# A change to a kernel

A Trainium2 kernel in raw Bass. Each change is traced through the code before it is run; then its result is given, and at the end why.

## The inputs

From the reference program:

~~~python
D_MODEL = 1024
BATCH = 1
SEQ = 256
DEPTH = 2
CHUNK = 64
EPS = 1e-6
GMLP_BLOCK = 128
A_HEADS = 4
A_WIDTH = D_MODEL // 2
A_HEAD_DIM = A_WIDTH // A_HEADS
POOL_WINDOWS = (2, 4, 8, 16)
B_GROUPS = len(POOL_WINDOWS)
B_WIDTH = D_MODEL // 2
B_GROUP_DIM = B_WIDTH // B_GROUPS
AB_IN_WIDTH = 2 * A_WIDTH + B_WIDTH
AB_OUT_WIDTH = A_WIDTH + B_WIDTH
RWKV_HEAD_DIM = 64
RWKV_HEADS = D_MODEL // RWKV_HEAD_DIM
DECAY_RANK = max(32, round(1.8 * D_MODEL ** 0.5 / 32) * 32)
AAA_RANK = max(32, round(1.8 * D_MODEL ** 0.5 / 32) * 32)
MV_RANK = max(32, round(1.3 * D_MODEL ** 0.5 / 32) * 32)
GATE_RANK = max(32, round(0.6 * D_MODEL ** 0.8 / 32) * 32)
GN_EPS = 64e-5
FFN_HIDDEN = ((8 * D_MODEL // 3 + 255) // 256) * 256
N_EVEN = (DEPTH + 1) // 2
N_ODD = DEPTH // 2
DEPTH_2 = 1
CONV_DIM = 1024
CONV_KERNEL = 31
N_HEADS = 8
QK_NOPE_DIM = 128
QK_ROPE_DIM = 64
V_HEAD_DIM = 128
Q_LORA_RANK = 384
KV_LORA_RANK = 256
ROPE_THETA = 10000.0
Q_BLOCK = 128
N_BRANCHES = 2
def setup_inputs(seed=0):
    out = dict(first_inputs(seed))
    for name, value in second_inputs(seed + 1).items():
        if name != "x":
            out[name + "_2"] = value
    return out
def setup_inputs(seed=0):
    import zlib
    import numpy as np
    out = dict(_drawn_inputs(seed))
    spreads = {}
    factors = {'ffn_norm': 2.889,
     'final_norm': 2.98,
     'sgu_gain': 6.13,
     'rwkv_w1': 8.0,
     'rwkv_w2': 8.0,
     'rwkv_a0': 3.2,
     'rwkv_a1': 3.386,
     'rwkv_a2': 3.439,
     'rwkv_k_k': 3.658,
     'rwkv_ln_w': 3.125,
     'rwkv_ln_b': 6.662,
     'b_ada_2': 3.875,
     'g_pre_mix_2': 7.677,
     'g_post_mix_2': 28.172,
     'g_pre_mlp_2': 24.687,
     'g_post_mlp_2': 30.048,
     'conv_b_2': 64.0,
     'conv_norm_g_2': 44.976,
     'conv_norm_b_2': 200.0,
     'q_norm_g_2': 8.0,
     'kv_norm_g_2': 8.0}
    for name, (base, spread) in spreads.items():
        noise = np.random.default_rng([zlib.crc32(name.encode()), seed]).standard_normal(out[name].shape)
        drawn = base * np.exp(spread * noise) if base else spread * noise
        out[name] = __import__('jax').numpy.asarray(drawn.astype(out[name].dtype))
    for name, factor in factors.items():
        out[name] = (out[name] * factor).astype(out[name].dtype)
    return out
~~~

## The kernel

This version passes the check below. Parts that the changes do not touch are left out, as marked.

~~~python
from contextlib import ExitStack
import numpy as np
import concourse.bass as bass
from concourse import mybir
F32 = mybir.dt.float32
F32R = mybir.dt.float32r
I32 = mybir.dt.int32
ACT = mybir.ActivationFunctionType
ALU = mybir.AluOpType
AX_X = mybir.AxisListType.X
P = 128
D = 1024
SEQ = 256
NT = SEQ // P
# ... lines 15 to 21 left out
NMLP = DFF // FC
# ... lines 23 to 31 left out
QL, KL = 384, 256
CK = 31
SLOT = 2048
# ... lines 35 to 86 left out
SHARED = {
# ... lines 88 to 113 left out
    "pe_17": (("wkv.x2", 4), ("pre2.T", 4)),
    "act_1": (("mix0.sq", 1), ("wkv.t4c", 4), ("gn_sq", 4), ("pre2.std", 2)),
    "act_2": (("mix0.std", 1), ("wkv.t8a", 4), ("gn_std", 4), ("pre2.xh", 4)),
    "act_3": (("mix0.xh", 8), ("wkv.r2a", 4), ("rw.xh", 4), ("post2.sq", 4)),
    "act_4": (("u_ready", 2), ("ffn1.sq", 1), ("post2.std", 2)),
    "act_5": (("v_ready", 2), ("wkv.r4a", 4), ("ffn1.std", 1)),
    "act_6": (("v_std", 1), ("ffn1.xh", 8)),
# ... lines 121 to 127 stand in the diff
    "act_14": (("mix1.sq", 2), ("lat", 4)),
    "act_15": (("mix1.std", 2), ("u_put", 4)),
    "act_16": (("mix1.hA", 8), ("lat_std", 1)),
# ... lines 131 to 135 left out
    "act_22": (("kk_sq", 1), ("lat_n", 4), ("qraw", 2)),
# ... lines 137 to 139 left out
    "act_26": (("pc", 1), ("at.e", 16)),
    "act_27": (("wkv.ar", 4), ("at.xh", 8)),
    "act_28": (("wkv.x2c", 4), ("conv_pe", 1)),
# ... lines 143 to 149 stand in the diff
    "act_36": (("gate_out", 4), ("pre2.sq", 2)),
    "dve_1": (("mix0.ss", 1), ("wkv.y8", 4), ("y_gated", 4), ("post2.add", 4)),
    "dve_2": (("mix0.rs", 1), ("wkv.y1", 4), ("rw.xl", 8)),
    "dve_3": (("cols", 1), ("mix1.add", 4)),
    "dve_4": (("wst", 1), ("ffn1.ss", 1)),
    "dve_5": (("mix0.xl", 8), ("ffn1.rs", 1)),
    "dve_6": (("v_ss", 1), ("ffn1.xl", 8)),
    "dve_7": (("v_normed", 2), ("ffn1.add", 4)),
    "dve_8": (("ya", 8), ("pre.xD", 1)),
# ... lines 159 to 165 stand in the diff
    "dve_16": (("mix1.hT", 8), ("glu", 8)),
    "dve_17": (("mix1.hn", 4), ("gates", 4)),
    "dve_18": (("mixed", 3), ("fin.rs", 1), ("lat_rs", 1)),
# ... lines 169 to 197 left out
def B(name):
    return BASE.get(name, 0)
IN_ORDER = (1, 2, 0)
OUT_ORDER = ((1, 1), (0, 1), (0, 0), (1, 0))
O_ORDER = ((0, 0), (1, 0), (0, 1), (1, 1))
class Plan:
    def __init__(self):
        self.uses, self.loads, self.next = [0, 0, 0], [0, 0, 0], 2
        self.order, self.at = [], {}
        self.spared = [0, 0, 0]
    def block(self, name, width=SLOT, dmas=1, slot=None, spare=False):
        s = self.next if slot is None else slot
        self.next = (s + 1) % 3
        self.loads[s] += 16 * dmas
        self.at[name] = (s, self.uses[s], self.loads[s], width)
        self.uses[s] += 1
        self.spared[s] += spare
        self.order.append(name)
    def loop(self, name, uses, dmas):
        self.at[name] = (list(self.uses), list(self.loads))
        for s in range(3):
            self.uses[s] += uses[s]
            self.loads[s] += 16 * uses[s] * dmas[s]
        self.uses[0] += 1
        self.loads[0] += 16
        self.next = 1
        self.order.append(name)
def make_plan():
    p = Plan()
    for n in IN_ORDER:
        for k in range(2):
            p.block(("ab_in", n, k))
    for n, k in OUT_ORDER:
        p.block(("ab_out", n, k))
    p.loop("ffn0", [NFFN, NFFN, NFFN - 1], [2, 2, 1])
    for w in ("k", "r", "v"):
        for n in range(2):
            for k in range(2):
                p.block((w, n, k))
    for (n, k), s, dmas in zip(O_ORDER, (2, 0, 1, 2), (1, 4, 4, 1)):
        p.block(("o", n, k), slot=s, dmas=dmas)
# ... lines 239 to 261 left out
def build(nc, A, masks_d, pool_d, out):
    plan = make_plan()
    ctx = ExitStack()
    with ctx:
# ... lines 266 to 268 left out
        def S(name):
            name = HOME.get(name, name)
            if name not in sems:
                sems[name] = ctx.enter_context(nc.semaphore(name.replace(".", "_")))
            return sems[name]
        raw = sb("raw", [P, 3, SLOT])
# ... lines 275 to 277 left out
        wh, wh_plain = rounded("wh", [P, 3, SLOT])
        wl, wl_plain = rounded("wl", [P, 3, SLOT])
        h = sb("h", [P, NT, D])
        xh = sb("xh", [P, KT, SEQ], F32R)
        xl, xl_plain = rounded("xl", [P, KT, SEQ])
# ... lines 283 to 293 left out
        lowr = sb("lowr", [P, 4 * SEQ])
# ... lines 295 to 299 left out
        ps = ctx.enter_context(nc.psum_tensor("ps", [P, 8, 512], F32))
        def W(i, off=0, n=2048):
            return wide[:, i * 2048 + off:i * 2048 + off + n]
# ... lines 303 to 314 left out
        def col(name, i=0):
            return cols[:, ROWS[name] + i:ROWS[name] + i + 1]
# ... lines 317 to 330 left out
        modc = sm(48)
# ... lines 332 to 346 left out
        raw_loaded = [S(f"raw_loaded{i}") for i in range(3)]
        hi_ready = [S(f"hi_ready{i}") for i in range(3)]
        lo_ready = [S(f"lo_ready{i}") for i in range(3)]
        w_used = [S(f"w_used{i}") for i in range(3)]
        def f32(ap):
            return ap.bitcast(F32)
        def used(eng, name):
            s, use, _, _ = plan.at[name]
            eng.wait_ge(w_used[s], use + 1)
        def kblock(w, n0, n, k):
            return w[k * 512:(k + 1) * 512, n0:n0 + n].rearrange("(a p) n -> p a n", p=P)
# ... lines 358 to 360 left out
        SRC = {"ab_in": A["ab_w_in"][0], "ab_out": A["ab_w_out"][0], "k": A["rwkv_w_k"][0], "r": A["rwkv_w_r"][0],
               "v": A["rwkv_w_v"][0], "o": A["rwkv_w_o"][0], "attn_out": A["w_attn_out_2"][0],
               "conv_out": A["w_conv_out_2"][0], "out": A["w_out_2"][0]}
        def sources(name):
            s, _, _, width = plan.at[name]
            flat = raw[:, s, 0:width]
            what = name[0]
            if what == "glu":
                v = flat.rearrange("p (a n) -> p a n", a=4)
                n0 = name[1] * 256
                return [(kblock(w_in, n0, 256, name[2]), v[:, :, 0:256]),
                        (kblock(w_in, D + n0, 256, name[2]), v[:, :, 256:512])]
            if what == "lat":
                n0, n = (LAT0, QL) if name[1] == 0 else (LAT0 + QL, KL + ROPE)
                return [(kblock(w_in, n0, n, name[2]), flat.rearrange("p (a n) -> p a n", a=4))]
            if what == "gate":
                return [(kblock(w_in, GATE0 + name[1] * 512, 512, name[2]), flat.rearrange("p (a n) -> p a n", a=4))]
            if what == "uq":
                return [(A["w_uq_2"][0][:, name[1] * 384:(name[1] + 1) * 384].rearrange("(a p) n -> p a n", p=P),
                         flat.rearrange("p (a n) -> p a n", a=3))]
# ... lines 381 to 386 stand in the diff
        def _(sp):
            def load_block(name):
                s, use, _, _ = plan.at[name]
                if name == ("o",) + O_ORDER[0]:
                    recurrence_loads()
                if name[0] == "o" and name[1:] != O_ORDER[-1]:
                    return
                if name[0] == "o":
# ... lines 395 to 402 stand in the diff
                sp.dma_start(wl_plain[:, s * SLOT:(s + 1) * SLOT].rearrange("p (a n) -> p a n", a=4), kblock(SRC["o"], name[1] * 512, 512, name[2]))\
                  .then_inc(raw_loaded[s], 16)
            def in_pieces(name, g):
                s, use, _, _ = plan.at[name]
                sp.wait_ge(w_used[s], use)
                for a, step in enumerate(("wkv.gkv", "wkv.x4", "wkv.t2", "wkv.t4")):
                    sp.wait_ge(S(step), B(step) + g + 1)
                    r0, n0 = name[2] * 512 + a * P, name[1] * 512
                    sp.dma_start(wl_plain[:, s * SLOT + a * 512:s * SLOT + (a + 1) * 512], SRC["o"][r0:r0 + P, n0:n0 + 512])\
                      .then_inc(raw_loaded[s], 16)
# ... lines 413 to 424 left out
            def a_columns(groups):
# ... lines 426 to 429 left out
                for g in groups:
# ... lines 431 to 433 left out
                    for half in range(2):
                        for other in range(2):
                            src = half ^ other
                            sp.dma_start(ga[64 * half:64 * half + 64, src, :, 1, :],
                                         a_[64 * src:64 * src + 64, g % 2, g // 2, other, :, :]).then_inc(S(f"wkv.a{g % 2}"), 16)
# ... lines 439 to 451 left out
            def load_ffn(l):
                uses, _ = plan.at[f"ffn{l}"]
                gate, up, down = A["ffn_w_gate"][l], A["ffn_w_up"][l], A["ffn_w_down"][l]
                def load_gu(c):
                    n0 = c * FC if isinstance(c, int) else sp.snap(c * FC)
                    for k in range(2):
                        dst = raw[:, k, :].rearrange("p (a n) -> p a n", a=4)
# ... lines 459 to 481 left out
            def load_mlp():
                uses, _ = plan.at["mlp"]
                up, down = A["w_mlp_in_2"][0], A["w_mlp_out_2"][0]
                def load_up(s, c, use):
                    n0 = c * FC if isinstance(c, int) else sp.snap(c * FC)
                    sp.wait_ge(lo_ready[s], uses[s] + use)
                    sp.dma_start(raw[:, s, :].rearrange("p (a n) -> p a n", a=KT),
                                 up[:, bass.ds(n0, FC)].rearrange("(a p) n -> p a n", p=P)).then_inc(raw_loaded[s], 16)
                def load_down(c, s, use):
                    r0 = c * FC if isinstance(c, int) else sp.snap(c * FC)
                    sp.wait_ge(lo_ready[s], uses[s] + use)
                    sp.dma_start(raw[:, s, :].rearrange("p (a n) -> p a n", a=2),
                                 down[bass.ds(r0, FC), :].rearrange("(a p) n -> p a n", p=P)).then_inc(raw_loaded[s], 16)
# ... lines 495 to 503 left out
            sp.dma_start(h[:, :, :], A["x"][0].rearrange("(t p) n -> p t n", p=P)).then_inc(S("x_loaded"), 16)
            for name in plan.order[0:3]:
# ... lines 506 to 518 stand in the diff
                    load_mlp()
                else:
                    load_block(name)
# ... lines 522 to 531 left out
        def _(pool):
            nc.gpsimd.memset(ones[:, :], 1.0).then_inc(S("ones"), 1)
            pool.wait_ge(S("ones"), B("ones") + 1)
            nc.gpsimd.memset(lowr[64:65, 0:2 * SEQ], 1.0).then_inc(S("lowr_one"), 1)
# ... lines 536 to 580 left out
        def _(pe):
# ... lines 582 to 590 left out
            def arrive(name):
                s, use, _, _ = plan.at[name]
                pe.wait_ge(lo_ready[s], use + 1)
                return s
            def half(s, kts, outs, n, start, stop, j0=0):
                for t in range(NT):
                    for j, kt in enumerate(kts):
                        w = slice((j0 + j) * n, (j0 + j + 1) * n)
                        m = mm3(outs[t], xh[:, kt, tok(t)], xl[:, kt, tok(t)], wh[:, s, w], wl[:, s, w],
                                start and j == 0, stop and j == len(kts) - 1)
                return m
# ... lines 602 to 606 left out
            def linear(what, xname, n_chunks, xcount=0, n=512, free=None, after=None, by_tile=False, c0=0):
                for c in range(c0, n_chunks):
                    if free:
                        free(c)
                    o = [ps[:, 2 * t + c if by_tile else 2 * (c % 2) + t, 0:n] for t in range(NT)]
                    for k in range(2):
                        s = arrive((what, c, k))
                        if c == 0:
                            pe.wait_ge(S(xname), B(xname) + xcount + 4 * (k + 1))
                        half(s, range(4 * k, 4 * k + 4), o, n, k == 0, k == 1).then_inc(w_used[s], 1)
                        if after and (c, k) in after:
                            after[c, k]()
# ... lines 619 to 660 left out
            def ffn_loop(l, added):
                f = f"ffn{l}"
                uses, _ = plan.at[f]
# ... lines 664 to 700 left out
            def mlp_loop():
                uses, _ = plan.at["mlp"]
# ... lines 703 to 712 left out
                def body(c, s_next, use_next, before_last=False):
# ... lines 714 to 726 left out
                    down_part(2, 1, False).then_inc(w_used[2], 1)
                def first_body():
                    pe.wait_ge(S("pre2.xl"), B("pre2.xl") + 2)
                    up(0, 0, 0, range(0, 4))
                    up(1, 0, 0, range(0, 4))
                    pe.wait_ge(S("pre2.xl"), B("pre2.xl") + 4)
                    up(0, 0, 0, range(4, KT))
                    tile_transposes("pre2", 1)
                    up(1, 0, 0, range(4, KT))
                    spin(7, 6)
                    pe.wait_ge(S("pre2.xl"), B("pre2.xl") + 6)
                    up(0, 0, 1, range(0, 4))
                    pe.wait_ge(S("pre2.xl"), B("pre2.xl") + 8)
# ... lines 740 to 747 left out
                    down_part(2, 1, True).then_inc(w_used[2], 1)
# ... lines 749 to 754 left out
                pe.wait_ge(S("mlp.gl"), B("mlp.gl") + NMLP)
                pe.wait_ge(lo_ready[0], uses[0] + NMLP // 2 + 1)
                last_down("mlp")
# ... lines 758 to 764 stand in the diff
            turn(ps[:, 0, 0:P], W(6, 0, P))
            turn(ps[:, 0, P:P + 5], W(6, P, P)[0:5, :], 5).then_inc(S("cols_T"), 1)
            pe.wait_ge(S("x_loaded"), B("x_loaded") + 16)
            raw_transposes("mix0", range(4))
# ... lines 769 to 779 left out
            def in_product(c, k):
                s = arrive(("ab_in", c, k))
                o = [ps[:, in_bank[c] + t, :] for t in range(NT)]
# ... lines 783 to 791 stand in the diff
            pe.wait_ge(S("mix0.xl"), B("mix0.xl") + 8)
            in_product(1, 1)
            in_product(2, 0)
# ... lines 795 to 853 left out
            hT, xx = W3(0, KT), W3(1, KT)
            spin(7, 4)
            tile_transposes("mix1", 0)
            spin(7, 8)
            tile_transposes("mix1", 1)
# ... lines 859 to 924 left out
            def T(g, name, p, e, q, w=CH):
                half, slot = PLACE(name, p, e, q)
# ... lines 927 to 1214 left out
                tile_transposes("pre", 0)
# ... lines 1216 to 1219 left out
                tile_transposes("pre", 1)
# ... lines 1221 to 1287 left out
            ro = W(3, 0, 1280).rearrange("p (t n) -> p t n", t=NT)
# ... lines 1289 to 1376 left out
            sq = W3(5, KT)
            def conv_mean():
                pe.wait_ge(S("at.xl"), B("at.xl") + NH)
                pe.wait_ge(S("cv_sum"), B("cv_sum") + 1)
                pe.matmul(ps[:, 4, 0:SEQ], ones[:, :], sq[:, 0, :], start=True, stop=True).then_inc(S("cmean"), 1)
            def conv_var():
                pe.wait_ge(S("cv_sum"), B("cv_sum") + 2)
                pe.matmul(ps[:, 5, 0:SEQ], ones[:, :], sq[:, 0, :], start=True, stop=True).then_inc(S("cvar"), 1)
            ao_free(0)
            for c in range(2):
# ... lines 1387 to 1393 left out
                half(s, range(2, 4), o, 512, False, False, 2).then_inc(w_used[s], 1)
# ... lines 1395 to 1399 left out
                half(s, range(4, 8), o, 512, False, True).then_inc(w_used[s], 1)
            ym = W3(9, NT)
            def mixed_transposes(kps):
                pe.wait_ge(S("ymix"), B("ymix") + 2 * (kps[0] // 2 + 1))
                for kp in kps:
                    for j in range(2):
                        for t in range(NT):
# ... lines 1407 to 1413 stand in the diff
                hi, lo = spare[c] if k else (wh[:, s, :], wl[:, s, :])
                for j in range(4):
                    kt, w = 4 * k + j, slice(j * 512, (j + 1) * 512)
                    m = mm3(ps[:, 2 * t + c, :], xh[:, kt, tok(t)], xl[:, kt, tok(t)], hi[:, w], lo[:, w], kt == 0, kt == KT - 1)
# ... lines 1418 to 1422 left out
            out_part(1, 0, 1).then_inc(w_used[plan.at["out", 1, 0][0]], 1)
# ... lines 1424 to 1426 left out
            out_part(0, 0, 1).then_inc(w_used[plan.at["out", 0, 0][0]], 1)
            out_part(0, 1, 1).then_inc(S("out.t"), 1)
            tile_transposes("pre2", 0)
# ... lines 1430 to 1432 left out
        def _(act):
            n_chain = [0]
            def link(ins):
                ins.then_inc(S("act_chain"), 1)
                n_chain[0] += 1
                act.wait_ge(S("act_chain"), B("act_chain") + n_chain[0])
            def split_hi(s, use, loaded, width=SLOT, spared=0):
                act.wait_ge(raw_loaded[s], loaded)
                if not isinstance(use, int) or use > 0:
                    act.wait_ge(w_used[s], use - spared)
                if not isinstance(use, int):
                    act.wait_ge(raw_loaded[s], 16)
                act.activation(wh[:, s, 0:width], raw[:, s, 0:width], ACT.Copy).then_inc(hi_ready[s], 1)
# ... lines 1446 to 1465 left out
            def norm_hi(name, gain, base, dst=None, sem=".xh", kps=range(4)):
                for kp in kps:
                    act.wait_ge(S(name + ".T"), B(name + ".T") + kp + 1)
                    for j in range(2):
                        kt = 2 * kp + j
                        d = xh if dst is None else dst
                        act.activation(d[:, kt, :], ps[:, 4 + kp, j * SEQ:(j + 1) * SEQ], ACT.Identity,
                                       scale=col(gain, base + kt)).then_inc(S(name + sem), 1)
            def modulated(name, t, k, scale, shift, n):
                act.wait_ge(S(name + ".T"), B(name + ".T") + 2 * t + k + 1)
                for j in range(4):
                    kt = 4 * k + j
                    act.activation(hT_of[name][:, kt, t * P:(t + 1) * P], turned(name, t, k)[:, j, :], ACT.Identity,
                                   scale=scale[:, kt:kt + 1], bias=shift[:, kt:kt + 1]).then_inc(S(name + ".hA"), 1)
# ... lines 1480 to 1483 left out
            def spare_hi(n):
                s, _, loaded, _ = plan.at["out", n, 1]
                act.wait_ge(raw_loaded[s], loaded)
                act.activation(spare[n][0][:, :], raw[:, s, :], ACT.Copy).then_inc(hi_ready[s], 1)
            def split_in_place(name):
                s, use, loaded, _ = plan.at[name]
# ... lines 1490 to 1535 left out
            def mlp_loop():
                uses, loads = plan.at["mlp"]
                free = [n - m for n, m in zip(uses, plan.spared)]
                def up(s, use):
                    split_hi(s, uses[s] + use, loads[s] + 16 * use + 16, spared=plan.spared[s])
                def body(c, s, use, more):
                    if isinstance(c, int) and c == 0:
                        split_hi(2, uses[2], loads[2] + 16, spared=plan.spared[2])
                    act.wait_ge(w_used[s], free[s] + use + 1)
# ... lines 1545 to 1558 left out
                    if not last:
                        act.wait_ge(w_used[2], free[2] + c)
# ... lines 1561 to 1574 left out
            act.dma_start(masks[:, MHEAD:NMASK], masks_d[:, MHEAD:NMASK]).then_inc(S("more_masks"), 16)
            act.wait_ge(S("ones"), B("ones") + 1)
            act.activation(first, ones[:, 0:1], ACT.Identity)
# ... lines 1578 to 1586 stand in the diff
            act.wait_ge(S("masks"), B("masks") + 16)
            norm_std("mix0", "x_loaded", 16)
            split(("ab_in", 2, 1))
            act.wait_ge(S("mix0.rs"), B("mix0.rs") + 1)
# ... lines 1591 to 1593 left out
            for t in range(NT):
                act.activation(za[:, t, AW:D], ps[:, t, :], ACT.Gelu, scale=nrs["mix0"][:, t:t + 1]).then_inc(S("v_ready"), 1)
# ... lines 1596 to 1600 left out
            for t in range(NT):
                act.activation(zb[:, t, :], ps[:, 2 + t, :], ACT.Copy, scale=nrs["mix0"][:, t:t + 1]).then_inc(S("zb_ready"), 1)
            split(("ab_out", 1, 1), ("ab_out", 0, 1))
            used(act, ("ab_in", 0, 0))
            for b in range(2):
                act.wait_ge(S("yb_T"), B("yb_T") + b + 1)
                for j in range(2):
                    kt = 2 * b + j
                    act.activation(xh[:, kt, :], ps[:, 6 + b, j * SEQ:(j + 1) * SEQ], ACT.Identity,
                                   scale=col("pool_scale", kt)).then_inc(S("ab.yh"), 1)
            used(act, ("ab_in", 0, 1))
            for t in range(NT):
                act.activation(za[:, t, 0:AW], ps[:, t, :], ACT.Gelu, scale=nrs["mix0"][:, t:t + 1]).then_inc(S("u_ready"), 1)
# ... lines 1614 to 1645 left out
            for t, k in ((0, 1), (1, 0)):
                act.wait_ge(S("mix1.T"), B("mix1.T") + 2 * t + k + 1)
                for j in range(4):
                    kt = 4 * k + j
                    act.activation(hT_of["mix1"][:, kt, t * P:(t + 1) * P], turned("mix1", t, k)[:, j, :], ACT.Identity,
                                   scale=col("mix_norm", KT + kt)).then_inc(S("mix1.hA"), 1)
# ... lines 1652 to 1904 left out
            lat = W(3, 0, 2 * 704).rearrange("p (t n) -> p t n", t=NT)
# ... lines 1906 to 1931 left out
            for c in range(4):
# ... lines 1933 to 1943 left out
                if c == 2:
                    for kt in range(5):
                        act.wait_ge(S("lq.T"), B("lq.T") + kt // 2 + 1)
                        act.activation(latent(0, kt), ps[:, 4 + kt // 2, (kt % 2) * SEQ:(kt % 2 + 1) * SEQ], ACT.Identity,
                                       scale=col("q_norm_g_2", kt) if kt < 3 else col("kv_norm_g_2", kt - 3)).then_inc(S("lq.xh"), 1)
# ... lines 1949 to 1956 left out
            qraw = W(8, 0, 2 * 9 * 64).rearrange("p (t n) -> p t n", t=NT)
# ... lines 1958 to 2027 left out
            for kt in range(KT - CONV_PE, KT):
                act.activation(W3(2, KT)[:, kt, :], CONV_OUT(ps, kt), ACT.Identity, bias=col("conv_b_2", kt)).then_inc(S("conv_pe"), 1)
            split(("attn_out", 1, 1))
            cv = W3(2, KT)
            for k in range(2):
# ... lines 2033 to 2036 left out
                act.activation(W3(5, KT)[:, o, :], cv[:, o, :], ACT.Square).then_inc(S("csq"), 1)
            split(("conv_out", 0, 0))
            act.wait_ge(S("cv_ss"), B("cv_ss") + 1)
            act.activation(lowr[:, 256:512], lowr[:, 256:512], ACT.Sqrt).then_inc(S("cv_std"), 1)
            act.activation(unused, eps, ACT.Silu)
# ... lines 2042 to 2054 stand in the diff
            spare_hi(0)
            spare_hi(1)
            copy_hi("ym", (4, 5, 6, 7), (2, 3))
            sqrt_table()
            shift2 = modc[:, 3 * KT:4 * KT]
            act.wait_ge(S("modc"), B("modc") + 2)
# ... lines 2061 to 2063 left out
            def post_square(t, c):
                act.wait_ge(S("out.t"), B("out.t") + 2 * t + c + 1)
                half_square("post1", t, c, nss["post1"][:, t:t + 1] if c else left[:, t:t + 1])
                act.wait_ge(S("post1.sq"), B("post1.sq") + 2 * t + c + 1)
                if c == 0:
                    act.activation(left_eps[:, t:t + 1], left[:, t:t + 1], ACT.Identity, bias=eps).then_inc(S("post1.a"), 1)
                else:
                    act.wait_ge(S("post1.a"), B("post1.a") + t + 1)
                    act.activation(nsd["post1"][:, t:t + 1], nss["post1"][:, t:t + 1], ACT.Sqrt, bias=left_eps[:, t:t + 1])\
                       .then_inc(S("post1.std"), 1)
            def row_std(t):
                act.wait_ge(S("post1.add"), B("post1.add") + 2 * (t + 1))
                row_square("pre2", h[:, t, :], t, W3(9, NT)[:, t, :])
                act.wait_ge(S("pre2.sq"), B("pre2.sq") + t + 1)
                act.activation(nsd["pre2"][:, t:t + 1], nss["pre2"][:, t:t + 1], ACT.Sqrt, bias=eps).then_inc(S("pre2.std"), 1)
# ... lines 2079 to 2085 left out
            act.wait_ge(S("pre2.hT"), B("pre2.hT") + 4)
# ... lines 2087 to 2107 left out
        def _(v):
            n_chain = [0]
            def link(ins):
                ins.then_inc(S("dve_chain"), 1)
                n_chain[0] += 1
                v.wait_ge(S("dve_chain"), B("dve_chain") + n_chain[0])
# ... lines 2114 to 2118 left out
            def split(*names):
                for name in names:
                    s, use, _, width = plan.at[name]
                    split_lo(s, use, width)
            def spare_lo(n):
                s, use, _, _ = plan.at["out", n, 1]
# ... lines 2125 to 2150 left out
            def normed(name, t):
                v.wait_ge(S(name + ".std"), B(name + ".std") + t + 1)
                link(v.reciprocal(nrs[name][:, t:t + 1], nsd[name][:, t:t + 1]))
                for k in range(2):
                    src = (u_fin if name == "pre" else h)[:, t, k * 512:(k + 1) * 512]
# ... lines 2156 to 2205 left out
            def ffn_loop(f, uses, ride=(0, 0, 0, 0), before_gl=None):
                def body(i, last):
# ... lines 2208 to 2226 left out
                    hi, lo = (xh, xl) if last else (gh, gl)
# ... lines 2228 to 2241 left out
            def mlp_loop():
                uses, _ = plan.at["mlp"]
                def body(c, s, use, more):
# ... lines 2245 to 2262 left out
                    hi, lo = (xh, xl) if isinstance(c, int) and c == NMLP - 1 else (gh, gl)
# ... lines 2264 to 2273 left out
                body(NMLP - 1, 1, NMLP // 2 - 1, False)
            v.wait_ge(S("cols_T"), B("cols_T") + 1)
            v.tensor_copy(cols[:, 0:CONVW], ps[:, 0, 0:CONVW]).then_inc(S("cols"), 1)
# ... lines 2277 to 2284 stand in the diff
            norm_lo("mix0", "mix_norm", 0, kps=(2, 3))
            split(("ab_in", 1, 1), ("ab_in", 2, 0))
            v.wait_ge(S("x_loaded"), B("x_loaded") + 16)
            row_scales("mix0")
            split(("ab_in", 2, 1))
# ... lines 2290 to 2310 left out
            for b in range(2):
                v.wait_ge(S("ab.yh"), B("ab.yh") + 2 * (b + 1))
                for j in range(2):
                    kt = 2 * b + j
                    v.scalar_tensor_tensor(out=xl[:, kt, :], in0=ps[:, 6 + b, j * SEQ:(j + 1) * SEQ], scalar=col("pool_scale", kt),
                                           in1=f32(xh[:, kt, :]), op0=ALU.mult, op1=ALU.subtract).then_inc(S("ab.xl"), 1)
# ... lines 2317 to 2342 left out
            hT, xx = W3(0, KT), W3(1, KT)
# ... lines 2344 to 2347 left out
                    v.tensor_scalar(hT[:, kt, t * P:(t + 1) * P], turned("mix1", t, k)[:, j, :], col("mix_norm", KT + kt), None, ALU.mult)\
# ... lines 2349 to 2655 left out
            v.tensor_copy(xh[:, 0:4, 0:P], hT_of["pre"][:, 0:4, 0:P]).then_inc(S("pre.xD"), 1)
# ... lines 2657 to 2661 left out
            s_, use_, _, _ = plan.at["glu", 0, 1]
# ... lines 2663 to 2675 left out
            cv = W3(2, KT)
            taps = [(kt, k) for tiles in CONV_DVE for k in range(CK) for kt in tiles]
            step_of = {tap: n + 1 for n, tap in enumerate(taps)}
            def conv(n):
                for _ in range(min(n, len(taps))):
                    kt, k = taps.pop(0)
                    w = cols[:, CONVW + kt * CK + k:CONVW + kt * CK + k + 1]
                    src = upad[:, kt, k:k + SEQ]
                    if k == 0:
                        v.wait_ge(S("u_put"), B("u_put") + kt // 2 + 1)
                        m = v.tensor_scalar(cv[:, kt, :], src, w, col("conv_b_2", kt), ALU.mult, ALU.add)
                    else:
                        v.wait_ge(S("conv_step"), B("conv_step") + step_of[kt, k - 1])
                        m = v.scalar_tensor_tensor(out=cv[:, kt, :], in0=src, scalar=w, in1=cv[:, kt, :], op0=ALU.mult, op1=ALU.add)
                    m.then_inc(S("conv_step"), 1)
# ... lines 2691 to 2737 left out
            lat = W(3, 0, 2 * 704).rearrange("p (t n) -> p t n", t=NT)
# ... lines 2739 to 2744 left out
            for name in [("gate", 1, 1), ("gate", 2, 0), ("gate", 2, 1), ("gate", 3, 0)]:
                split(name)
                conv(7)
            split(("gate", 3, 1), ("uq", 0))
            for b in range(3):
                v.wait_ge(S("lq.xh"), B("lq.xh") + min(2 * b + 2, 5))
                for kt in range(2 * b, min(2 * b + 2, 5)):
                    v.scalar_tensor_tensor(out=latent(1, kt), in0=ps[:, 4 + b, (kt % 2) * SEQ:(kt % 2 + 1) * SEQ],
# ... lines 2753 to 2786 stand in the diff
                b = i % 2
                v.wait_ge(S("at.e"), B("at.e") + 2 * (i + 1))
                link(v.reciprocal(arec[:, 2 * b:2 * b + 2], asum[:, 2 * b:2 * b + 2]))
# ... lines 2790 to 2793 left out
            def out_lo(i):
                v.wait_ge(S("at.xh"), B("at.xh") + i + 1)
                v.tensor_tensor(xl[:, i, :], ps[:, 4 + i % 2, 0:SEQ], f32(xh[:, i, :]), ALU.subtract).then_inc(S("at.xl"), 1)
# ... lines 2797 to 2805 left out
            for i in range(0, NH, 2):
# ... lines 2807 to 2813 left out
                conv(2)
                finish(i + 1)
                conv(1)
                if i:
# ... lines 2818 to 2824 stand in the diff
            conv(len(taps))
            sq = W3(5, KT)
            def tile_sum(first):
                for n in (4, 2, 1):
                    src = cv if n == 4 and first else sq
                    m = v.tensor_tensor(sq[:, 0:n, :], src[:, 0:n, :], src[:, n:2 * n, :], ALU.add)
# ... lines 2831 to 2841 left out
            for k in range(2):
                o = slice(4 * k, 4 * k + 4)
                v.tensor_tensor(cv[:, o, :], cv[:, o, :], cmean.unsqueeze(1).to_broadcast([P, 4, SEQ]), ALU.subtract).then_inc(S("cv_c"), 1)
# ... lines 2845 to 2849 left out
            def attention_gated(c):
                used(v, ("attn_out", c, 1))
                for t in range(NT):
                    o = slice(c * 512, (c + 1) * 512)
                    v.tensor_tensor(ym[:, t, o], ps[:, 2 * c + t, :], gates[:, t, D + c * 512:D + (c + 1) * 512], ALU.mult)\
                     .then_inc(S("yb"), 1)
            attention_gated(0)
            v.wait_ge(S("cvar"), B("cvar") + 1)
            v.tensor_scalar(lowr[:, 256:512], ps[:, 5, 0:SEQ], 1.0 / D, EPS, ALU.mult, ALU.add).then_inc(S("cv_ss"), 1)
            v.wait_ge(S("cv_std"), B("cv_std") + 1)
            link(v.reciprocal(lowr[:, 768:1024], lowr[:, 256:512]))
            for k in range(2):
# ... lines 2862 to 2872 stand in the diff
            for c in range(2):
                if c:
                    split(("out", 0, 0))
                    copy_lo("ym", (4, 5, 6, 7), (0, 1))
                    split(("out", 1, 0))
                used(v, ("conv_out", c, 1))
# ... lines 2879 to 2889 left out
            def added(name, t, n):
                v.wait_ge(S(name + ".std"), B(name + ".std") + t + 1)
# ... lines 2892 to 2901 left out
            def gained_part(t, c):
                v.wait_ge(S("out.t"), B("out.t") + 2 * t + c + 1)
                v.wait_ge(S("post1.sq"), B("post1.sq") + 2 * t + c + 1)
# ... lines 2905 to 2942 left out
NS_BANK, Y_BANK, RW_BANKS = ((2, 6), (6, 7)), ((2, 6), (4, 6)), (2, 3, 4, 5)
# ... lines 2944 to 2991 left out
def PLACE(name, p, e, q):
    crossed, by_gram = WKV_AT[name]
    half = p ^ (crossed & (q // 2))
# ... lines 2995 to 3040 left out
~~~

## The check

Each version is built for the chip and then run in the instruction-level simulator with its race detector on. The run must end, and the outputs must be finite and agree with the reference within bounds. A version can fail by a data race, a semaphore race, a deadlock, NaN or inf, wrong values, a read of memory that it has not written, or a refusal by the build. The simulator fills memory that was never written with NaN and refuses most reads of bytes that still belong to an earlier tile.

## Change 1, to the kernel above

~~~diff
--- before.py
+++ after.py
@@ -121,7 +121,7 @@
     "act_7": (("zb_ready", 2), ("wkv.done", 4), ("fin.sq", 2)),
     "act_8": (("ab.yh", 4), ("fin.std", 2)),
     "act_9": (("ab.xh", 2), ("pre.sq", 2), ("fin.root", 1)),
-    "act_10": (("in0.hi", 1), ("ffn0.sq", 1), ("pre.std", 2)),
+    "act_10": (("in0.hi", 2), ("ffn0.sq", 1), ("pre.std", 2)),
     "act_11": (("ffn0.std", 1), ("pre.xh", 3), ("fin.h", 2)),
     "act_12": (("ffn0.xh", 8), ("pre.hA", 8), ("sincos", 1)),
     "act_13": (("c_act", 1), ("rw_mu", 1), ("glu.half", 1), ("glu_s", 8)),
@@ -143,7 +143,7 @@
     "act_29": (("wkv.gkvc", 4), ("csq", 2)),
     "act_30": (("wkv.x4c", 4), ("cv_std", 1)),
     "act_31": (("wkv.t2c", 4), ("cv_act", 8), ("post2.a", 2)),
-    "act_32": (("wkv.r1c", 4), ("cv.xh", 2), ("pre2.hA", 8)),
+    "act_32": (("wkv.r1c", 4), ("cv.xh", 4), ("pre2.hA", 8)),
     "act_33": (("wkv.mtc", 4), ("ym.xh", 4), ("post1.a", 2)),
     "act_34": (("wkv.hc", 4), ("post1.sq", 4)),
     "act_35": (("acc_zero", 3), ("post1.std", 2)),
@@ -159,7 +159,7 @@
     "dve_9": (("pooled", 2), ("wkv.st", 4)),
     "dve_10": (("ab.xl", 8), ("fin.u", 4)),
     "dve_11": (("mix0.add", 4), ("pre.hn", 4)),
-    "dve_12": (("in0.lo", 1), ("ffn0.ss", 1), ("mix1.xx", 2), ("modc", 2)),
+    "dve_12": (("in0.lo", 2), ("ffn0.ss", 1), ("mix1.xx", 2), ("modc", 2)),
     "dve_13": (("ffn0.rs", 1), ("pre.hT", 8)),
     "dve_14": (("ffn0.xl", 8), ("pre.xl", 8)),
     "dve_15": (("ffn0.add", 4), ("angle", 1)),
@@ -381,6 +381,9 @@
             if what == "ukv":
                 return [(A["w_ukv_2"][0][:, name[1] * 1024:(name[1] + 1) * 1024].rearrange("(a p) n -> p a n", p=P),
                          flat.rearrange("p (a n) -> p a n", a=2))]
+            if name == ("ab_in", IN_ORDER[0], 0):
+                v = flat.rearrange("p (a n) -> p a n", a=4)
+                return [(kblock(SRC[what], name[1] * 512, 512, 0)[:, o, :], v[:, o, :]) for o in (slice(0, 2), slice(2, 4))]
             return [(kblock(SRC[what], name[1] * 512, 512, name[2]), flat.rearrange("p (a n) -> p a n", a=4))]
         block = ctx.enter_context(nc.Block())
         @block.sync
@@ -395,8 +398,9 @@
                     sp.wait_ge(S("wkv.done"), B("wkv.done") + NG)
                 if use:
                     sp.wait_ge(lo_ready[s], use)
-                for src, dst in sources(name):
-                    sp.dma_start(dst, src).then_inc(raw_loaded[s], 16)
+                for n, (src, dst) in enumerate(sources(name)):
+                    first_half = name == ("ab_in", IN_ORDER[0], 0) and n == 0
+                    sp.dma_start(dst, src).then_inc(S("in0.raw") if first_half else raw_loaded[s], 16)
             def in_place(name):
                 s, use, _, _ = plan.at[name]
                 sp.wait_ge(w_used[s], use)
@@ -506,13 +510,15 @@
                 load_block(name)
             sp.dma_start(W3(4, 4, 0, 512), A["sgu_w_s"][0].rearrange("h i j -> i h j")).then_inc(S("sgu_w"), 16)
             sp.dma_start(W(6, 256, D)[0:CK, :], A["conv_w_2"][0]).then_inc(S("conv_rows"), 16)
+            load_block(plan.order[3])
             sp.dma_start(W3(4, 4, 1024, 512), A["pool_w"][0].rearrange("g c d -> c g d")).then_inc(S("mixw"), 16)
             sp.dma_start(W(4, 1536, 512), A["sgu_gain"][0].partition_broadcast(P)).then_inc(S("mixw"), 16)
             sp.dma_start(W(3, 0, 12 * P), pool_d).then_inc(S("mixw"), 16)
-            load_block(plan.order[3])
+            load_block(plan.order[4])
+            load_block(plan.order[5])
             sp.dma_start(ccol, A["c_2"][0].rearrange("(p k) -> p k", k=KT)).then_inc(S("c_loaded"), 16)
             sp.dma_start(posi[:, :], A["positions_2"][0].rearrange("(t p) -> p t", p=P), allow_slow_non_contiguous=True).then_inc(S("pos"), 16)
-            for name in plan.order[4:]:
+            for name in plan.order[6:]:
                 if name in ("ffn0", "ffn1"):
                     load_ffn(int(name[3]))
                 elif name == "mlp":
@@ -758,7 +764,7 @@
             def turn(dst, src, nk=P):
                 return pe.transpose(dst, src, masks[0:nk, 0:nk])
             pe.wait_ge(S("ones"), B("ones") + 1)
-            for _ in range(12):
+            for _ in range(14):
                 pe.matmul(ps[:, 1, 0:P], ones[:, :], ones[:, :], start=True, stop=True)
             pe.wait_ge(S("masks"), B("masks") + 16)
             pe.wait_ge(S("rows"), B("rows") + 16 * 2)
@@ -783,9 +789,10 @@
                 half(s, range(4 * k, 4 * k + 4), o, 512, k == 0, k == 1).then_inc(w_used[s], 1)
             pe.wait_ge(S("cols"), B("cols") + 1)
             pe.wait_ge(S("mix0.xl"), B("mix0.xl") + 2)
-            pe.wait_ge(S("in0.lo"), B("in0.lo") + 1)
             s0, o0 = plan.at["ab_in", 1, 0][0], [ps[:, t, :] for t in range(NT)]
-            half(s0, range(0, 2), o0, 512, True, False)
+            for kt in range(2):
+                pe.wait_ge(S("in0.lo"), B("in0.lo") + kt + 1)
+                half(s0, range(kt, kt + 1), o0, 512, kt == 0, False, kt)
             pe.wait_ge(S("mix0.xl"), B("mix0.xl") + 4)
             arrive(("ab_in", 1, 0))
             half(s0, range(2, 4), o0, 512, False, False, 2).then_inc(w_used[s0], 1)
@@ -1407,7 +1414,15 @@
                             kt = 2 * kp + j
                             m = turn(ps[:, 4 + kp, j * SEQ + t * P:j * SEQ + (t + 1) * P], ym[:, t, kt * P:(kt + 1) * P])
                     m.then_inc(S("ym.T"), 1)
-            linear("conv_out", "cv.xl", 2, free=lambda c: pe.wait_ge(S("yb"), B("yb") + 2 * (c + 1)),
+            pe.wait_ge(S("yb"), B("yb") + 2)
+            o = [ps[:, t, :] for t in range(NT)]
+            for k in range(2):
+                s = arrive(("conv_out", 0, k))
+                for j in range(2):
+                    pe.wait_ge(S("cv.xl"), B("cv.xl") + 4 * k + 2 * j + 2)
+                    m = half(s, range(4 * k + 2 * j, 4 * k + 2 * j + 2), o, 512, k + j == 0, k + j == 2, 2 * j)
+                m.then_inc(w_used[s], 1)
+            linear("conv_out", "cv.xl", 2, c0=1, free=lambda c: pe.wait_ge(S("yb"), B("yb") + 2 * (c + 1)),
                    after={(1, 0): lambda: mixed_transposes((0, 1))})
             def out_part(c, k, t):
                 s = arrive(("out", c, k))
@@ -1578,9 +1593,12 @@
             act.wait_ge(S("cols"), B("cols") + 1)
             s0, _, loaded, _ = plan.at["ab_in", 1, 0]
             norm_hi("mix0", "mix_norm", 0, kps=(0,))
+            act.wait_ge(S("in0.raw"), B("in0.raw") + 16)
+            for kt in range(2):
+                o = slice(kt * 512, (kt + 1) * 512)
+                act.activation(wh[:, s0, o], raw[:, s0, o], ACT.Copy).then_inc(S("in0.hi"), 1)
+            norm_hi("mix0", "mix_norm", 0, kps=(1,))
             act.wait_ge(raw_loaded[s0], loaded)
-            act.activation(wh[:, s0, 0:D], raw[:, s0, 0:D], ACT.Copy).then_inc(S("in0.hi"), 1)
-            norm_hi("mix0", "mix_norm", 0, kps=(1,))
             act.activation(wh[:, s0, D:2 * D], raw[:, s0, D:2 * D], ACT.Copy).then_inc(hi_ready[s0], 1)
             norm_hi("mix0", "mix_norm", 0, kps=(2, 3))
             split(("ab_in", 1, 1), ("ab_in", 2, 0))
@@ -2042,13 +2060,14 @@
             split(("conv_out", 0, 1))
             for k in range(2):
                 act.wait_ge(S("cv_n"), B("cv_n") + k + 1)
-                for kt in range(4 * k, 4 * k + 4):
-                    act.activation(cv[:, kt, :], cv[:, kt, :], ACT.Silu, bias=col("conv_norm_b_2", kt), scale=col("conv_norm_g_2", kt))\
-                       .then_inc(S("cv_act"), 1)
-                used(act, ("attn_out", 1, k))
-                o = slice(4 * k, 4 * k + 4)
-                act.wait_ge(S("cv_act"), B("cv_act") + 4 * (k + 1))
-                act.activation(xh[:, o, :], cv[:, o, :], ACT.Copy).then_inc(S("cv.xh"), 1)
+                for j in range(2 * k, 2 * k + 2):
+                    for kt in range(2 * j, 2 * j + 2):
+                        act.activation(cv[:, kt, :], cv[:, kt, :], ACT.Silu, bias=col("conv_norm_b_2", kt), scale=col("conv_norm_g_2", kt))\
+                           .then_inc(S("cv_act"), 1)
+                    used(act, ("attn_out", 1, k))
+                    o = slice(2 * j, 2 * j + 2)
+                    act.wait_ge(S("cv_act"), B("cv_act") + 2 * (j + 1))
+                    act.activation(xh[:, o, :], cv[:, o, :], ACT.Copy).then_inc(S("cv.xh"), 1)
             split(("conv_out", 1, 0), ("conv_out", 1, 1), ("out", 0, 0))
             copy_hi("ym", (4, 5, 6, 7), (0, 1))
             split(("out", 1, 0))
@@ -2277,8 +2296,10 @@
             v.wait_ge(S("cols"), B("cols") + 1)
             s0 = plan.at["ab_in", 1, 0][0]
             norm_lo("mix0", "mix_norm", 0, kps=(0,))
-            v.wait_ge(S("in0.hi"), B("in0.hi") + 1)
-            v.tensor_tensor(wl[:, s0, 0:D], raw[:, s0, 0:D], f32(wh[:, s0, 0:D]), ALU.subtract).then_inc(S("in0.lo"), 1)
+            for kt in range(2):
+                o = slice(kt * 512, (kt + 1) * 512)
+                v.wait_ge(S("in0.hi"), B("in0.hi") + kt + 1)
+                v.tensor_tensor(wl[:, s0, o], raw[:, s0, o], f32(wh[:, s0, o]), ALU.subtract).then_inc(S("in0.lo"), 1)
             norm_lo("mix0", "mix_norm", 0, kps=(1,))
             v.wait_ge(hi_ready[s0], 1)
             v.tensor_tensor(wl[:, s0, D:2 * D], raw[:, s0, D:2 * D], f32(wh[:, s0, D:2 * D]), ALU.subtract).then_inc(lo_ready[s0], 1)
@@ -2753,34 +2774,27 @@
                                            scalar=col("q_norm_g_2", kt) if kt < 3 else col("kv_norm_g_2", kt - 3), in1=f32(latent(0, kt)),
                                            op0=ALU.mult, op1=ALU.subtract).then_inc(S("lq.xl"), 1)
             conv(14)
-            for name, n in [(("uq", 1), 7), (("uq", 2), 7), (("uq", 3), 9), (("ukv", 0), 9), (("ukv", 1), 0)]:
+            for name, n in [(("uq", 1), 7), (("uq", 2), 7), (("uq", 3), 5), (("ukv", 0), 2), (("ukv", 1), 0)]:
                 split(name)
                 conv(n)
             qraw = W(8, 0, 2 * 9 * 64).rearrange("p (t n) -> p t n", t=NT)
             ro = W(3, 0, 1280).rearrange("p (t n) -> p t n", t=NT)
             v.wait_ge(S("qraw"), B("qraw") + 2)
             v.wait_ge(S("lq.T"), B("lq.T") + 3)
-            for t in range(NT):
-                m = v.tensor_copy(qraw[:, t, 512:576], lat[:, t, QL + KL:704])
-            link(m)
+            link(v.tensor_copy(qraw[:, :, 512:576], lat[:, :, QL + KL:704]))
             v.wait_ge(S("sincos"), B("sincos") + 1)
-            ropet = W(10, 0, 2 * 288)
-            for t in range(NT):
-                src = qraw[:, t, :].rearrange("p (h x c) -> p h x c", x=2, c=32)
-                dst = ro[:, t, 0:576].rearrange("p (h x c) -> p h x c", x=2, c=32)
-                sn = lowr[:, t * 32:(t + 1) * 32].unsqueeze(1).to_broadcast([P, 9, 32])
-                cs = lowr[:, 64 + t * 32:64 + (t + 1) * 32].unsqueeze(1).to_broadcast([P, 9, 32])
-                ta = ropet[:, 0:288].rearrange("p (h c) -> p h c", c=32)
-                tb = ropet[:, 288:576].rearrange("p (h c) -> p h c", c=32)
-                v.tensor_tensor(dst[:, :, 0, :], src[:, :, 0, :], cs, ALU.mult)
-                v.tensor_tensor(dst[:, :, 1, :], src[:, :, 1, :], cs, ALU.mult)
-                v.tensor_tensor(ta, src[:, :, 1, :], sn, ALU.mult)
-                link(v.tensor_tensor(tb, src[:, :, 0, :], sn, ALU.mult))
-                v.tensor_tensor(dst[:, :, 0, :], dst[:, :, 0, :], ta, ALU.subtract)
-                link(v.tensor_tensor(dst[:, :, 1, :], dst[:, :, 1, :], tb, ALU.add))
-                v.tensor_copy(ro[:, t, 576:640], ro[:, t, 512:576]).then_inc(S("roped"), 1)
+            src = qraw.rearrange("p t (h x c) -> p t h x c", x=2, c=32)
+            dst = ro[:, :, 0:576].rearrange("p t (h x c) -> p t h x c", x=2, c=32)
+            sn, cs = [lowr[:, o:o + 64].rearrange("p (t c) -> p t c", t=NT).unsqueeze(2).to_broadcast([P, NT, 9, 32]) for o in (0, 64)]
+            v.tensor_tensor(dst[:, :, :, 0, :], src[:, :, :, 0, :], cs, ALU.mult)
+            link(v.tensor_tensor(dst[:, :, :, 1, :], src[:, :, :, 1, :], cs, ALU.mult))
+            v.tensor_tensor(src[:, :, :, 0, :], src[:, :, :, 0, :], sn, ALU.mult)
+            link(v.tensor_tensor(src[:, :, :, 1, :], src[:, :, :, 1, :], sn, ALU.mult))
+            v.tensor_tensor(dst[:, :, :, 0, :], dst[:, :, :, 0, :], src[:, :, :, 1, :], ALU.subtract)
+            link(v.tensor_tensor(dst[:, :, :, 1, :], dst[:, :, :, 1, :], src[:, :, :, 0, :], ALU.add))
+            v.tensor_copy(ro[:, :, 576:640], ro[:, :, 512:576]).then_inc(S("roped"), 2)
             split(("attn_out", 0, 0))
-            conv(7)
+            conv(16)
             pp = [W3(10, NT, 512 * b, 512) for b in range(2)]
             causal = [masks[:, MI["causal"] - P * t:MI["causal"] + P] for t in range(NT)]
             def finish(i):
@@ -2818,7 +2832,7 @@
                     out_lo(i - 1)
                 else:
                     split(("attn_out", 0, 1))
-                conv(5)
+                conv(5 if i else 2)
             out_lo(NH - 2)
             conv(2)
             out_lo(NH - 1)
@@ -2862,11 +2876,11 @@
                 o = slice(4 * k, 4 * k + 4)
                 v.tensor_tensor(cv[:, o, :], cv[:, o, :], lowr[:, 768:1024].unsqueeze(1).to_broadcast([P, 4, SEQ]), ALU.mult).then_inc(S("cv_n"), 1)
             split(("conv_out", 0, 0))
-            for k in range(2):
-                v.wait_ge(S("cv.xh"), B("cv.xh") + k + 1)
-                o = slice(4 * k, 4 * k + 4)
-                v.tensor_tensor(xl[:, o, :], cv[:, o, :], f32(xh[:, o, :]), ALU.subtract).then_inc(S("cv.xl"), 4)
-                if k == 0:
+            for j in range(4):
+                v.wait_ge(S("cv.xh"), B("cv.xh") + j + 1)
+                o = slice(2 * j, 2 * j + 2)
+                v.tensor_tensor(xl[:, o, :], cv[:, o, :], f32(xh[:, o, :]), ALU.subtract).then_inc(S("cv.xl"), 2)
+                if j == 1:
                     attention_gated(1)
                     split(("conv_out", 0, 1))
             split(("conv_out", 1, 0), ("conv_out", 1, 1))
~~~

### Trace

1. Hunks in order.
 - SHARED: totals in0.hi 1→2, cv.xh 2→4, in0.lo 1→2.
 - `sources`: the first block ("ab_in",1,0) becomes two DMAs.
 - `load_block`: the first of those increments S("in0.raw").
 - Sync queue: order[3] moves ahead of the mixw loads; order[4] and order[5] move ahead of c_loaded and pos.
 - PE: 12→14 warm-up matmuls; the first in-product is cut per kt; conv_out chunk 0 is written out in four halves.
 - ACT: in0.hi in two pieces, cv.xh in four.
 - DVE: in0.lo in two pieces, conv tap counts, rope over both t at once and in place in qraw, cv.xl in four.

2. Semaphore totals. ACT runs `for kt in range(2)` with `then_inc(S("in0.hi"), 1)`: 2. DVE does the same for in0.lo: 2. cv.xh is incremented for j = 0,1 (k=0) and 2,3 (k=1): 4. cv.xl is 4 × 2 = 8, as the old 2 × 4. cv_act stays 8, roped stays 2 (one increment of 2). These match the table, so later names on act_10, act_32 and dve_12 get right bases if BASE is the running sum; the code forming BASE is left out.

3. Does in0.raw break the raw_loaded count? `p.block` adds 16 × 1 for this block, so `loaded` is 16 on slot 2 (next starts at 2). The DMA for n=0 goes to in0.raw and the n=1 DMA to raw_loaded[2]: 16. The name is absent from the printed SHARED rows; HOME.get then returns it and B gives 0 by default. ACT waits 16 before reading raw[0:512] and raw[512:1024]; v[:, 0:2, :] is columns 0:1024, so both pieces are covered. The columns D:2D wait raw_loaded ≥ 16, which only the second DMA can supply: the load of order[3] into slot 2 waits lo_ready[2] ≥ 1, which follows that read. Each in-flight half has its own semaphore, as the Trainium skill's DMA page asks.

4. One more hardware semaphore is taken. The skill gives 256 per core; the number in use cannot be formed from printed lines. This stays a small open risk.

5. Can the sync reorder deadlock? Slots: (1,0)→2, (1,1)→0, (2,0)→1, (2,1)→2 use 1, (0,0)→0 use 1, (0,1)→1 use 1. order[3] waits lo_ready[2] ≥ 1, order[4] lo_ready[0] ≥ 1, order[5] lo_ready[1] ≥ 1. DVE reaches these after cols, norm_lo, in0.lo, then `split(("ab_in", 1, 1), ("ab_in", 2, 0))`. ACT reaches its part through norm_hi and the same two splits, printed without a gap. PE must give cols_T and mix0.T, needing rows, masks and x_loaded; x_loaded is issued earlier and none is a moved DMA. Nothing printed before those splits waits on mixw, c_loaded or pos. sgu_w and conv_rows are still issued first. The remaining loop starts at order[6], so no block is lost or doubled.

6. Does reloading raw slot 2 overtake a reader? lo_ready[2] is incremented by the DVE subtraction on D:2D, which follows the two 0:D subtractions on the same strict FIFO engine, and those follow ACT's reads through in0.hi. Ordered.

7. PE first product. kt=0: waits in0.lo ≥ 1, `half(s0, range(0,1), o0, 512, True, False, 0)` uses wh/wl columns 0:512 with start. kt=1: waits 2, columns 512:1024, start False. DVE's piece kt writes exactly kt*512:(kt+1)*512. mix0.xl ≥ 2 covers both xh/xl tiles. Then `half(..., range(2, 4), ..., 2)` continues unchanged. The two extra warm-ups only rewrite bank 1 columns 0:128, started anew later by the True start flag.

8. PE conv_out chunk 0. The old o for c=0 was ps[:, 0+t], equal to the new list. (k,j) runs (0,0) start, (0,1), (1,0), (1,1) stop since k+j==2. Kts are 0-1, 2-3, 4-5, 6-7; j0 = 0, 2, 0, 2 picks the right 512-columns. cv.xl waits are 2, 4, 6, 8. One w_used increment per k on its last matmul. yb ≥ 2 precedes, as free(0) did. `linear(..., c0=1)` then does c=1 with free(1) = yb ≥ 4 and its full cv.xl waits. No count is lost.

9. ACT and DVE around cv.xh. Trip j=0: Silu on kt 0,1, cv_act ≥ 2, copy to xh[0:2]. j=1: kt 2,3, ≥ 4. j=2: cv_n ≥ 2, used attn_out (1,1), ≥ 6. j=3: ≥ 8. `used(act, ("attn_out", 1, k))` guards the overwrite of xh and, through cv.xh, of xl. DVE j waits cv.xh ≥ j+1, subtracts the same two tiles; attention_gated(1) still comes after tiles 0..3, at j==1. PE's yb ≥ 2 comes from attention_gated(0), earlier. ACT's loop waits nothing from DVE beyond cv_n, already issued, so no cycle.

10. Rope: does the in-place write destroy a value still needed? The first two products read src0 and src1 times cs into ro; the second is linked, so DVE waits its completion. Then src0 *= sn and src1 *= sn, linked. Then dst0 -= src1·sn and dst1 += src0·sn, linked: x0·c − x1·s and x1·c + x0·s, as the old ta and tb. Each in-place operand coincides exactly with its input, so there is no shifted overlap. The unlinked first of each pair precedes the linked one on the FIFO queue.

11. Rope aliasing: lat and ro both begin at W(3,0). lat's columns 640:704 of t=0 lie at 640..703, inside ro t=1. The copy into qraw is one instruction and is linked before any ro write, and lq.T ≥ 3 has ended PE's transposes of lat. Closed by `link(v.tensor_copy(qraw[:, :, 512:576], ...))`. Are there other qraw readers? None is printed after; ACT's part there is left out.

12. Shapes: qraw is [P,2,9,2,32], the operand [P,2,9,32]; ro strides 640/64/1; sn and cs are lowr[t*32+c] with step 0 over h, from 0 and 64, as before. That is three free dims per operand. The skill's scalar-operand page calls this layout three 3-D patterns; with the partition carried apart through num_active_channels it fits. ropet in W(10) only loses its writes and reads. `roped` by 2 happens after both t, so a wait on 1 or 2 is met later but safely.

13. Conv counts: 21 instead of 32 taps in the split loop, then 16 for 7, and 2 instead of 5 at i=0. `conv(len(taps))` drains the remainder before tile_sum. Each tap waits the exact step of its predecessor through step_of, whose numbers follow tap order and not call sites. The only foreign wait is u_put, already passed by the first taps of the tiles or met by ACT earlier.

14. Weighing: no hunk leads to a failure. The riskiest new access is the in-place product on qraw, closed by the two `link` calls around it; next is the split first load, closed by the in0.raw wait of 16. Remaining doubt lies in unseen lines (semaphore total, other qraw readers). The forecast is that the version should pass.

Verdict before the run: it passes the check (chance of passing: 85 in 100).

### Result

The version passed the check. It also gave the right result on a Trainium2 chip.

## Why change 1 passed

A near version failed with a semaphore race:

~~~text
SemaphoreRace: Activation (I-5882) waits for semaphore $102 raw_loaded2 >= 16, which can be met by SP (I-64) (incremented it to 16) and also by SP (I-65) (incremented it to 32): on hardware the wait may pass after either.
~~~

From that version to this one:

~~~diff
--- before.py
+++ after.py
@@ -227,5 +227,5 @@
     for n in IN_ORDER:
         for k in range(2):
-            p.block(("ab_in", n, k), dmas=2 if (n, k) == (IN_ORDER[0], 0) else 1)
+            p.block(("ab_in", n, k))
     for n, k in OUT_ORDER:
         p.block(("ab_out", n, k))
@@ -399,6 +399,7 @@
                 if use:
                     sp.wait_ge(lo_ready[s], use)
-                for src, dst in sources(name):
-                    sp.dma_start(dst, src).then_inc(raw_loaded[s], 16)
+                for n, (src, dst) in enumerate(sources(name)):
+                    first_half = name == ("ab_in", IN_ORDER[0], 0) and n == 0
+                    sp.dma_start(dst, src).then_inc(S("in0.raw") if first_half else raw_loaded[s], 16)
             def in_place(name):
                 s, use, _, _ = plan.at[name]
@@ -1593,5 +1594,5 @@
             s0, _, loaded, _ = plan.at["ab_in", 1, 0]
             norm_hi("mix0", "mix_norm", 0, kps=(0,))
-            act.wait_ge(raw_loaded[s0], 16)
+            act.wait_ge(S("in0.raw"), B("in0.raw") + 16)
             for kt in range(2):
                 o = slice(kt * 512, (kt + 1) * 512)
~~~

The place most easily broken is the first weight block, now loaded by two DMAs into slot 2 with a reader that starts after the first. In the near version `dmas=2` counted both on raw_loaded[2], and ACT's `act.wait_ge(raw_loaded[s0], 16)` was meant to stand for the first half. The message says that this wait can be met by SP (I-64), which makes it 16, and also by SP (I-65), which makes it 32. The DMA page gives the chip's reason: up to 16 engines finish independently, and a later DMA's early completions can fill an earlier one's count.

The version that passes gives the first half its own semaphore, `S("in0.raw") if first_half else raw_loaded[s]`. ACT waits `S("in0.raw")` at 16 before the columns 0:512 and 512:1024, and raw_loaded at `loaded` (16, with dmas back to 1) before D:2D. Only the second DMA can supply that 16, because the next load into slot 2, `load_block(plan.order[3])`, first waits lo_ready[2] ≥ 1.

The other rewrites hold in the printed lines. The in-place rope is kept right by the `link` that ends each pair of products. The conv_out halves wait cv.xl at 2, 4, 6 and 8.

The trace in hindsight. The forecast was right. Step 3 decided it, with the cause that the near version shows, though step 14 ranked the qraw products as riskier. Step 8 is false in "its full cv.xl waits": in `linear` that wait stands under `if c == 0:`, so `c0=1` makes none. It stays safe because chunk 0 on the same PE queue has already waited cv.xl ≥ 8. Step 4's semaphore total, the BASE sums in step 2, what lq.T covers and other qraw readers in step 11, and u_put in step 13 rested on left-out lines or a guess. The passing check settles the semaphore total for the build, and shows no race or wrong value from the others there; the chip run gave the right result.

To carry over. When one load is split into two DMAs so that a reader can start after the first, check that the early wait is on a semaphore which the second DMA does not increment (unless that increment is ordered after the wait or after the first DMA's increments), and that the planned count for the shared one drops to match.
